# Extra PE ordering edges between the second RWKV group's chunk recurrence and the attention-projection filler GEMMs

A Trainium2 kernel in Tile, reviewed for correctness before it was run.

## The reference

~~~python
import math
import jax, jax.numpy as jnp
from jax import lax
import numpy as np
D_MODEL = 1024
BATCH = 1
SEQ = 512
DEPTH = 1
HEAD_DIM = 64
RWKV_HEADS = 12
RWKV_WIDTH = RWKV_HEADS * HEAD_DIM
DECAY_LORA = 64
ICLR_LORA = 64
GATE_LORA = 128
ATTN_GROUPS = ((128, 1), (512, 4), (2048, 16))
HEADS_PER_GROUP = 4
ATTN_HEADS = HEADS_PER_GROUP * len(ATTN_GROUPS)
ATTN_WIDTH = ATTN_HEADS * HEAD_DIM
ATTN_OUT_WIDTH = HEADS_PER_GROUP * HEAD_DIM
ATTN_BLOCK = 128
ROPE_THETA = 10000.0
D_FF = -(-8 * D_MODEL // (3 * 256)) * 256
SHIFT_WIDTH = 3 * RWKV_WIDTH + DECAY_LORA + ICLR_LORA + GATE_LORA
IN_WIDTH = SHIFT_WIDTH + 3 * ATTN_WIDTH + 2 * D_MODEL
NORM_EPS = 1e-6
GN_EPS = 64e-5
kernel_name = "hybrid_rwkv7_dilated_attn_gated_block"
def _split(t, sizes):
    idx = np.cumsum(sizes)[:-1].tolist()
    return jnp.split(t, idx, axis=-1)
def rms_norm(x, g):
    xf = x.astype(jnp.float32)
    y = xf * lax.rsqrt(jnp.mean(xf * xf, axis=-1, keepdims=True) + NORM_EPS)
    return (y * g.astype(jnp.float32)).astype(x.dtype)
def modulate(h, shift, scale):
    return h * (1.0 + scale[:, None, :]) + shift[:, None, :]
def token_shift(p):
    return jnp.pad(p, ((0, 0), (1, 0), (0, 0)))[:, :-1]
def apply_rope(t, pos):
    half = t.shape[-1] // 2
    inv_freq = ROPE_THETA ** (-jnp.arange(half, dtype=jnp.float32) / half)
    ang = pos.astype(jnp.float32)[:, None] * inv_freq[None, :]
    cos, sin = jnp.cos(ang), jnp.sin(ang)
    tf = t.astype(jnp.float32)
    t1, t2 = tf[..., :half], tf[..., half:]
    return jnp.concatenate([t1 * cos - t2 * sin, t2 * cos + t1 * sin], axis=-1).astype(t.dtype)
def rwkv7_recurrence(r, w, k, v, kk, a):
    B, S, H, N = r.shape
    def step(state, inp):
        r_t, w_t, k_t, v_t, kk_t, a_t = inp
        sa = -jnp.einsum('bhvk,bhk->bhv', state, kk_t)
        state = (state * w_t[:, :, None, :]
                 + sa[..., None] * (kk_t * a_t)[:, :, None, :]
                 + v_t[..., None] * k_t[:, :, None, :])
        y = jnp.einsum('bhvk,bhk->bhv', state, r_t)
        return state, y
    xs = tuple(jnp.moveaxis(t.astype(jnp.float32), 1, 0) for t in (r, w, k, v, kk, a))
    init = jnp.zeros((B, H, N, N), jnp.float32)
    _, ys = lax.scan(step, init, xs)
    return jnp.moveaxis(ys, 0, 1)
def rwkv7_mix(pr, pk, pv, pw, pa, pg, w0, w2, a0, a2, g2, k_k, k_a, r_k, lnx_w, lnx_b, w_a):
    B, S, _ = pr.shape
    f32 = jnp.float32
    heads = lambda t: t.reshape(B, S, RWKV_HEADS, HEAD_DIM)
    wf = (w0 + jnp.tanh(pw) @ w2).astype(f32)
    decay = jnp.exp(-jnp.exp(-jax.nn.softplus(-wf) - 0.5))
    a = jax.nn.sigmoid((a0 + pa @ a2).astype(f32))
    gate = (jax.nn.sigmoid(pg) @ g2).astype(f32)
    kk = heads((pk * k_k).astype(f32))
    kk = kk / jnp.maximum(jnp.linalg.norm(kk, axis=-1, keepdims=True), 1e-12)
    k = pk.astype(f32) * (1.0 + (a - 1.0) * k_a.astype(f32))
    rf, vf = heads(pr.astype(f32)), heads(pv.astype(f32))
    y = rwkv7_recurrence(rf, heads(decay), heads(k), vf, kk, heads(a))
    mean = jnp.mean(y, axis=-1, keepdims=True)
    var = jnp.mean(jnp.square(y - mean), axis=-1, keepdims=True)
    yn = ((y - mean) * lax.rsqrt(var + GN_EPS)).reshape(B, S, RWKV_WIDTH)
    yn = yn * lnx_w.astype(f32) + lnx_b.astype(f32)
    bonus = (jnp.sum(rf * heads(k) * r_k.astype(f32), axis=-1, keepdims=True) * vf).reshape(B, S, RWKV_WIDTH)
    return ((yn + bonus) * gate).astype(pr.dtype) @ w_a
def dilated_window_attn(q, k, v, window, dilation):
    B, H, S, hd = q.shape
    span = window // dilation
    n_prev = -(-span // ATTN_BLOCK)
    chunk = dilation * ATTN_BLOCK
    s_pad = -(-S // chunk) * chunk
    L = s_pad // dilation
    nb = L // ATTN_BLOCK
    def to_blocks(t):
        t = jnp.pad(t, ((0, 0), (0, 0), (0, s_pad - S), (0, 0)))
        t = t.reshape(B, H, L, dilation, hd).transpose(0, 1, 3, 2, 4)
        return t.reshape(B, H, dilation, nb, ATTN_BLOCK, hd)
    def with_prev(t):
        padded = jnp.pad(t, ((0, 0), (0, 0), (0, 0), (n_prev, 0), (0, 0), (0, 0)))
        return jnp.concatenate([padded[:, :, :, i:i + nb] for i in range(n_prev + 1)], axis=4)
    qb, kb, vb = to_blocks(q), to_blocks(k), to_blocks(v)
    kc, vc = with_prev(kb), with_prev(vb)
    s = jnp.einsum('bhrnqd,bhrnkd->bhrnqk', qb, kc, preferred_element_type=jnp.float32)
    s = s * (HEAD_DIM ** -0.5)
    n_keys = (n_prev + 1) * ATTN_BLOCK
    qi = jnp.arange(ATTN_BLOCK)[:, None]
    kj = jnp.arange(n_keys)[None, :]
    dist = qi + n_prev * ATTN_BLOCK - kj
    key_pos = jnp.arange(nb)[:, None, None] * ATTN_BLOCK + kj[None] - n_prev * ATTN_BLOCK
    valid = (dist >= 0) & (dist <= span) & (key_pos >= 0)
    s = jnp.where(valid, s, -jnp.inf)
    lse = jax.nn.logsumexp(s, axis=-1)
    p = jnp.exp(s - lse[..., None])
    o = jnp.einsum('bhrnqk,bhrnkd->bhrnqd', p, vc.astype(jnp.float32))
    o = o.reshape(B, H, dilation, L, hd).transpose(0, 1, 3, 2, 4).reshape(B, H, s_pad, hd)[:, :, :S]
    lse = lse.reshape(B, H, dilation, L).transpose(0, 1, 3, 2).reshape(B, H, s_pad)[:, :, :S]
    return o, lse
def dilated_attention_mix(pq, pk, pv, w_b):
    B, S, _ = pq.shape
    heads = lambda t: t.reshape(B, S, ATTN_HEADS, HEAD_DIM).transpose(0, 2, 1, 3)
    pos = jnp.arange(S)
    q, k, v = apply_rope(heads(pq), pos), apply_rope(heads(pk), pos), heads(pv)
    outs, lses = [], []
    for g, (window, dilation) in enumerate(ATTN_GROUPS):
        sl = slice(g * HEADS_PER_GROUP, (g + 1) * HEADS_PER_GROUP)
        o, l = dilated_window_attn(q[:, sl], k[:, sl], v[:, sl], window, dilation)
        outs.append(o)
        lses.append(l)
    outs = jnp.stack(outs)
    wts = jax.nn.softmax(jnp.stack(lses), axis=0)
    o = jnp.sum(wts[..., None] * outs, axis=0)
    o = o.transpose(0, 2, 1, 3).reshape(B, S, ATTN_OUT_WIDTH).astype(pq.dtype)
    return o @ w_b
def setup_inputs(seed: int = 0) -> dict:
    key = jax.random.key(seed)
    ks = iter(jax.random.split(key, 32))
    f32 = jnp.float32
    nrm = lambda shape, sc: jax.random.normal(next(ks), shape, f32) * sc
    L, D, RW = DEPTH, D_MODEL, RWKV_WIDTH
    return {
        "x": nrm((BATCH, SEQ, D), 1.0),
        "c": nrm((BATCH, D), 1.0),
        "w_ada": nrm((L, D, 6 * D), 0.5 * D ** -0.5),
        "b_ada": nrm((L, 6 * D), 0.02),
        "g_pre_mix": 1.0 + nrm((L, D), 0.05),
        "g_post_mix": 1.0 + nrm((L, D), 0.05),
        "w_in": nrm((L, D, IN_WIDTH), D ** -0.5),
        "mu_shift": jax.random.uniform(next(ks), (L, SHIFT_WIDTH), f32, 0.0, 1.0),
        "w0": jax.random.uniform(next(ks), (L, RW), f32, -5.0, -0.5),
        "w2": nrm((L, DECAY_LORA, RW), 0.1 * DECAY_LORA ** -0.5),
        "a0": nrm((L, RW), 0.5),
        "a2": nrm((L, ICLR_LORA, RW), 0.5 * ICLR_LORA ** -0.5),
        "g2": nrm((L, GATE_LORA, RW), GATE_LORA ** -0.5),
        "k_k": 0.85 + nrm((L, RW), 0.05),
        "k_a": 1.0 + nrm((L, RW), 0.05),
        "r_k": nrm((L, RWKV_HEADS, HEAD_DIM), 0.1),
        "lnx_w": 1.0 + nrm((L, RW), 0.05),
        "lnx_b": nrm((L, RW), 0.02),
        "w_a": nrm((L, RW, D), RW ** -0.5),
        "w_b": nrm((L, ATTN_OUT_WIDTH, D), ATTN_OUT_WIDTH ** -0.5),
        "w_out": nrm((L, D, D), D ** -0.5),
        "g_pre_ffn": 1.0 + nrm((L, D), 0.05),
        "g_post_ffn": 1.0 + nrm((L, D), 0.05),
        "w_ffn_in": nrm((L, D, 2 * D_FF), D ** -0.5),
        "w_ffn_out": nrm((L, D_FF, D), D_FF ** -0.5),
    }
def reference(x, c, w_ada, b_ada, g_pre_mix, g_post_mix, w_in, mu_shift, w0, w2, a0, a2, g2,
              k_k, k_a, r_k, lnx_w, lnx_b, w_a, w_b, w_out, g_pre_ffn, g_post_ffn,
              w_ffn_in, w_ffn_out):
    for i in range(DEPTH):
        mod = jax.nn.silu(c) @ w_ada[i] + b_ada[i]
        shift_m, scale_m, gate_m, shift_f, scale_f, gate_f = jnp.split(mod, 6, axis=-1)
        h = modulate(rms_norm(x, g_pre_mix[i]), shift_m, scale_m)
        p = h @ w_in[i]
        p_shift, pq, pk_att, pv_att, p_ga, p_gb = _split(
            p, [SHIFT_WIDTH, ATTN_WIDTH, ATTN_WIDTH, ATTN_WIDTH, D_MODEL, D_MODEL])
        p_shift = p_shift + mu_shift[i] * (token_shift(p_shift) - p_shift)
        pr, pk, pv, pw, pa, pg = _split(
            p_shift, [RWKV_WIDTH, RWKV_WIDTH, RWKV_WIDTH, DECAY_LORA, ICLR_LORA, GATE_LORA])
        y_a = rwkv7_mix(pr, pk, pv, pw, pa, pg, w0[i], w2[i], a0[i], a2[i], g2[i],
                        k_k[i], k_a[i], r_k[i], lnx_w[i], lnx_b[i], w_a[i])
        y_b = dilated_attention_mix(pq, pk_att, pv_att, w_b[i])
        merged = jax.nn.sigmoid(p_ga) * y_a + jax.nn.sigmoid(p_gb) * y_b
        x = x + gate_m[:, None, :] * rms_norm(merged @ w_out[i], g_post_mix[i])
        h = modulate(rms_norm(x, g_pre_ffn[i]), shift_f, scale_f)
        u, gt = jnp.split(h @ w_ffn_in[i], 2, axis=-1)
        f = (jax.nn.silu(u) * gt) @ w_ffn_out[i]
        x = x + gate_f[:, None, :] * rms_norm(f, g_post_ffn[i])
    return x
_drawn_inputs = setup_inputs
def setup_inputs(seed=0):
    import zlib
    import numpy as np
    out = dict(_drawn_inputs(seed))
    spreads = {}
    factors = {'g_post_mix': 3.384,
     'w2': 8.0,
     'k_k': 3.272,
     'k_a': 2.807,
     'lnx_w': 4.983,
     'lnx_b': 8.0,
     'g_pre_ffn': 2.806,
     'g_post_ffn': 4.11}
    for name, (base, spread) in spreads.items():
        noise = np.random.default_rng([zlib.crc32(name.encode()), seed]).standard_normal(out[name].shape)
        drawn = base * np.exp(spread * noise) if base else spread * noise
        out[name] = __import__('jax').numpy.asarray(drawn.astype(out[name].dtype))
    for name, factor in factors.items():
        out[name] = (out[name] * factor).astype(out[name].dtype)
    return out
~~~

## The kernel before

This version passed the check below.

Parts that the change does not touch are left out, as marked.

~~~python
import math
from contextlib import ExitStack
import numpy as np
import concourse.bass as bass
import concourse.tile as tile
from concourse import mybir
from concourse._compat import with_exitstack
F32 = mybir.dt.float32
F32R = mybir.dt.float32r
AF = mybir.ActivationFunctionType
ALU = mybir.AluOpType
AX = mybir.AxisListType
PSUM = bass.MemoryType.PSUM
DRAM = bass.MemoryType.DRAM
P = 128
D = 1024
S = 512
KT = D // P
NTT = S // P
HD = 64
NPAIR = 6
GP = 3
NCH = 8
C = 64
DFF = 2816
NF = DFF // P
KAPPA = math.exp(-0.5)
NEG = -1.0e30
EPS = 1e-6
GN_EPS = 64e-5
V_MU = 0
V_W0, V_A0, V_KK, V_KA, V_RK, V_LW, V_LB = (20 + 6 * i for i in range(7))
V_BADA = 62
V_GM = 110
V_GF = 118
V_PM = 126
V_PF = 134
NV = 142
C_ID = 0
C_BO = 128
C_MS = 256
C_MI = 320
NC1 = 384
A_COS = 0
A_SIN = 512
A_M0 = 0
A_M2 = 384
NC2 = 1024
NC3 = 512
W_RK = 0
W_ATT = 14
W_GATE = 32
W_B = 48
W_OUT = 50
W_FI = 58
W_FO = W_FI + 2 * NF
NW = W_FO + NF
RK_ORDER = [(a, p) for p in range(6) for a in "vrk" if not (a == "k" and p < 3) and (a, p) != ("r", 0)]
PRI = 1665
AWB = 6
APRI = 6681
XE = [0, 0]
BT = ["bcbccbbcyb", "bcbbbccbyc"]
WT = "bcbcbcbc"
GT = "yc"
SEQ = ["K5 Q2 r2 A1 A1 v0 v2 r1 A1 N0 v1",
       "G1 G2 G4 k5 G5 G3 G7 k3 k4 G6 N1 A1 A1 G8 A1 v3 A1 A1 r3 A1 v4 A1 A1 G0 A1 A1 K3 A1 A1 Q4 A1 r5 A1 r4 v5 G13",
       "V5 V1 V0 V4 V2 K0 V3 Q0 K2 A1 A1 K4 A1 A1 Q1 A1 K1 A1 Q3 A1 Q5",
       "G9 G10 G11 G12 G15 G14"]
JOINTS = [("lora0", "v2", 5), ("gram01", "G4", 6), ("gram02", "k5", 7), ("inv0", "G8", 3),
          ("gram10", "v5", 4), ("inv1", "K0", 1)]
@with_exitstack
def block_kernel(ctx, tc, x, vec, cst, cst2, cst3, crow, ada, win0, lora, wts, wa, out):
    nc = tc.nc
    V, A, G = nc.vector, nc.scalar, nc.gpsimd
    const = ctx.enter_context(tc.tile_pool(name="const", bufs=1))
    wp = ctx.enter_context(tc.tile_pool(name="wp", bufs=2))
    pp = ctx.enter_context(tc.tile_pool(name="pp", bufs=1, space=PSUM))
    NB = {"mm": 3, "b": 2, "c": 2, "y": 1}
    dp = ctx.enter_context(tc.tile_pool(name="dp", bufs=1, space=DRAM))
    cnt = [0]
    def nm(s):
        cnt[0] += 1
        return f"{s}_{cnt[0]}"
    def bank(tag="b"):
        return pp.tile([P, 512], F32, tag=tag, name=nm("ps"), bufs=NB[tag])
    def r32(ap):
        return ap.bitcast(F32)
    def mm(o, l, r, start, stop):
        i = nc.tensor.matmul(o, l, r, start=start, stop=stop)
        if joint[0] is not None:
            joined.setdefault(joint[0], []).append(i)
        return i
    joint, joined, steps = [None], {}, {}
    def ins_of(i):
        return i.ins if hasattr(i, "ins") else i
    def join():
        for name, item, k in JOINTS:
            if name in joined and item in steps:
                for i in joined.pop(name):
                    tc.add_manual_dep(ins_of(i), ins_of(steps[item][k]).name,
                                      mybir.DependencyInfo(mybir.DependencyClass.NoSync, mybir.DependencyReason.DATA), reason="joint")
    def split(hi, lo, src):
        A.copy(hi, src)
        V.tensor_tensor(out=lo, in0=src, in1=r32(hi), op=ALU.subtract)
    def weights(i, pool=None, src=None, n=1024, bufs=None):
        with tc.high_priority():
            raw = wp.tile([P, 1024], F32, tag="raw", name=nm("raw"), bufs=3)[:, 0:n]
            nc.sync.dma_start(raw, wts[i] if src is None else src)
            if pool is None:
                hi = wp.tile([P, 1024], F32R, tag="hi", name=nm("hi"))[:, 0:n]
                lo = wp.tile([P, 1024], F32R, tag="lo", name=nm("lo"))[:, 0:n]
            else:
                hi = pool.tile([P, 1024], F32R, tag="hx", name=nm("hx"), bufs=bufs)
                lo = pool.tile([P, 1024], F32R, tag="lx", name=nm("lx"), bufs=bufs)
            split(hi, lo, raw)
        return hi, lo
    def mm3(o, wh, wl, ah, al, start, stop):
        mm(o, wh, ah, start, False)
        mm(o, wh, al, False, False)
        return mm(o, wl, ah, False, stop)
    vc = const.tile([P, NV], F32, name="vc")
    cs1 = const.tile([P, NC1], F32, name="cs1")
    small = const.tile([P, 64], F32, name="small")
    ident = cs1[:, C_ID:C_ID + P]
    blockones = cs1[:, C_BO:C_BO + P]
    m_gram = cs1[:, C_MS:C_MS + 2 * C]
    scanmask = const.tile([P, 520], mybir.dt.bfloat16, name="scanmask")
    V.memset(scanmask, 1.0)
    V.memset(scanmask[:, 0:520:65], 0.0)
    eps_rms = small[:, 0:1]
    eps_gn = small[:, 1:2]
    V.memset(eps_rms, EPS)
    V.memset(eps_gn, GN_EPS)
    omu = const.tile([P, 20], F32, name="omu")
    oka = const.tile([P, 6], F32, name="oka")
    silur = const.tile([P, D], F32, name="silur")
    modv = const.tile([P, 48], F32, name="modv")
    modf = const.tile([P, 16], F32, name="modf")
    const.tile([P, 40], F32, name="pad_l")
    rpad = ctx.enter_context(tc.tile_pool(name="rpad", bufs=1, side="right"))
    rpad.tile([P, 120], F32, name="pad_r")
    def vcol(base, i):
        return vc[:, base + i:base + i + 1]
    def rstd_of(pool, ss, n, width, eps):
        t = pool.tile([P, width], F32, tag="rstd", name=nm("rstd"), bufs=2)
        A.activation(t, ss, AF.Sqrt, scale=1.0 / n, bias=eps)
        V.reciprocal(t, t)
        return t
    def ada_col(pool, tag, bufs, i, eng):
        aw = pool.tile([P, D], F32, tag=tag, name=nm("aw"), bufs=bufs)
        eng.dma_start(aw, ada[i])
        V.scalar_tensor_tensor(out=aw, in0=aw, scalar=1.0, in1=silur, op0=ALU.mult, op1=ALU.mult, accum_out=modv[:, i:i + 1])
    def ada_comb(q, gbase, comb, banks):
        cols = slice(8 * q, 8 * q + 8)
        V.tensor_tensor(out=modv[:, cols], in0=modv[:, cols], in1=vc[:, V_BADA + 8 * q:V_BADA + 8 * q + 8], op=ALU.add)
        V.tensor_tensor(out=modv[:, cols], in0=modv[:, cols], in1=vc[:, gbase:gbase + 8], op=ALU.mult)
        ps = bank(banks)
        nc.tensor.transpose(ps[0:8, 0:P], modv[:, cols], ident)
        A.copy(comb[0:8, 0:P], ps[0:8, 0:P])
        row = dp.tile([8, P], F32, name=f"row{q}")
        G.dma_start(row, comb[0:8, 0:P])
        G.dma_start(comb, row.rearrange("a b -> (a b)")[None, :].to_broadcast([P, D]))
    lo64, hi64 = slice(0, 64), slice(64, 128)
    d_gate = [dp.tile([P, S], F32, name=f"d_gate{i}") for i in range(16)]
    d_z = [dp.tile([P, S], F32, name=f"d_z{i}") for i in range(6)]
    d_q, d_k, d_v = ([[dp.tile([P, S], F32, name=f"d_{n}{g}{i}") for i in range(2)] for g in range(3)] for n in "qkv")
    phA = ExitStack()
    hp_ = phA.enter_context(tc.tile_pool(name="hp", bufs=1))
    hh = hp_.tile([P, KT, S], F32R, name="hh")
    hl = hp_.tile([P, KT, S], F32R, name="hl")
    gp = phA.enter_context(tc.tile_pool(name="gp", bufs=1))
    phR = ExitStack()
    lp = phR.enter_context(tc.tile_pool(name="lp", bufs=1))
    cs2 = lp.tile([P, NC2], F32, name="cs2")
    lw_h = lp.tile([P, S], F32R, name="lw_h")
    la_h = lp.tile([P, S], F32R, name="la_h")
    lw_l = lp.tile([P, S], F32R, name="lw_l")
    lg_h = lp.tile([P, S], F32R, name="lg_h")
    lg_l = lp.tile([P, S], F32R, name="lg_l")
    def tmp(tag="t", bufs=9):
        pool = gp if tag == "tg" else lp
        return pool.tile([P, S], F32, tag=tag, name=nm("t"), bufs=bufs)
    def shift_evac(ps, ci, dst):
        A.activation(dst, ps, AF.Copy, scale=omu[:, ci:ci + 1])
        V.scalar_tensor_tensor(out=dst[:, 1:S], in0=ps[:, 0:S - 1], scalar=vcol(V_MU, ci), in1=dst[:, 1:S], op0=ALU.mult, op1=ALU.add)
    def gemm_in(i, item=None):
        wh, wl = weights(i)
        ps = bank("mm")
        steps[item] = []
        for k in range(KT):
            w = slice(k * P, (k + 1) * P)
            steps[item].append(mm3(ps, wh[:, w], wl[:, w], hh[:, k, :], hl[:, k, :], k == 0, k == KT - 1))
        return ps
    def perm_view(t):
        return t.rearrange("p (r l) -> p l r", r=4)
    def nat_view(t):
        return t.rearrange("p (l r) -> p l r", r=4)
    def spill_qk(ps, g, hp, dst):
        sh = tmp("tg", 3)[:, 0:S]
        V.stream_shuffle(sh, ps, [i ^ 16 for i in range(32)])
        t1 = tmp("tg", 3)[:, 0:S]
        V.tensor_tensor(out=t1, in0=ps, in1=cs2[:, A_COS:A_COS + S], op=ALU.mult)
        V.tensor_tensor(out=sh, in0=sh, in1=cs2[:, A_SIN:A_SIN + S], op=ALU.mult)
        if g == 0:
            V.tensor_tensor(out=t1, in0=t1, in1=sh, op=ALU.add)
            G.dma_start(dst, t1)
        else:
            o = tmp("tg", 3)[:, 0:S]
            V.tensor_tensor(out=perm_view(o), in0=nat_view(t1), in1=nat_view(sh), op=ALU.add)
            G.dma_start(dst, o)
    pend = []
# ... lines 213 to 233 left out
    with ExitStack() as ph0:
        p0 = ph0.enter_context(tc.tile_pool(name="p0", bufs=1))
        xt = [p0.tile([P, D], F32, name=f"x{i}") for i in range(NTT)]
        ones = p0.tile([1, P], F32, name="ones")
        V.memset(ones, 1.0)
        cr = p0.tile([1, D], F32, name="cr")
# ... lines 240 to 248 left out
        ss = p0.tile([P, 4], F32, name="ss")
# ... lines 250 to 252 left out
        for i in range(NTT):
            junk = p0.tile([P, D], F32, tag="junk", name=nm("junk"), bufs=2)
# ... lines 255 to 265 left out
        bp1 = p0.tile([P, 8], F32, name="bp1")
        V.tensor_scalar(out=bp1, in0=vc[:, V_BADA + 8:V_BADA + 16], scalar1=1.0, scalar2=None, op0=ALU.add)
        acc6 = [bank(t) for t in ("mm", "mm", "mm", "c", "c", "y")]
        xT = p0.tile([P, KT, S], F32, name="xT")
# ... lines 270 to 274 left out
        def stage(j):
            hi = wp.tile([P, 1024], F32R, tag="hi", name=nm("hi"))[:, 0:768]
            lo = wp.tile([P, 1024], F32R, tag="lo", name=nm("lo"))[:, 0:768]
            for q in ((1, 0) if j == 0 else (0, 1)):
                ada_col(p0, "aw", AWB, 8 * q + j, nc.sync)
            raw = wp.tile([P, 1024], F32, tag="raw", name=nm("raw"), bufs=3)[:, 0:768]
# ... lines 281 to 286 left out
            md = p0.tile([P, 2], F32, tag="md", name=nm("md"), bufs=2)
# ... lines 288 to 295 left out
            hf = p0.tile([P, S], F32, tag="hf", name=nm("hf"), bufs=2)
# ... lines 297 to 330 left out
    rp = phR.enter_context(tc.tile_pool(name="rp", bufs=1))
# ... lines 332 to 337 left out
    def key_norm(gi):
        ssq = lp.tile([P, GP, 8], F32, tag="ssq", name=nm("ssq"), bufs=2)
        for p in range(GP):
            pi = gi * GP + p
            k0 = rkv["k", pi]
            sq = tmp("tg", 3)[:, 0:S]
            A.activation(sq, k0, AF.Square, scale=vcol(V_KK, pi))
            pss = bank(BT[gi][0])
            for t in range(NTT):
                mm(pss[:, 2 * t:2 * t + 2], sq[:, t * P:(t + 1) * P], blockones[:, 0:P:64], True, True)
            V.tensor_scalar(out=ssq[:, p, :], in0=pss[:, 0:8], scalar1=1e-24, scalar2=None, op0=ALU.max)
        rnt = lp.tile([P, GP, 8], F32, tag="rnt", name=nm("rnt"), bufs=2)
        A.activation(rnt, ssq, AF.Sqrt)
        V.reciprocal(rnt, rnt)
        rnts[gi] = rnt
    def rwkv_group(gi):
        p0i = gi * GP
        raw = wp.tile([P, 1024], F32, tag="raw", name=nm("raw"), bufs=3)
        nc.sync.dma_start(raw[:, 0:384], lora[gi][:, 0:384])
        uw = lp.tile([P, 384], F32R, tag="uw", name=nm("uw"))
        ua = lp.tile([P, 384], F32R, tag="ua", name=nm("ua"))
        split(uw[lo64], uw[hi64], raw[lo64, 0:384])
        split(ua[hi64], ua[lo64], raw[hi64, 0:384])
        rnt = rnts[gi]
        Sg = [None] * GP
        AR = [None] * GP
        BN = [None] * GP
        bonus = [None] * GP
        UV = rp.tile([P, NCH, 2, GP, HD], F32, tag="UV", name=nm("UV"))
        G.memset(UV[0:64, 0], 0.0)
        dg = rp.tile([P, 32], F32, tag="dg", name=nm("dg"))[:, 0:(NCH - 1) * GP].rearrange("p (c a) -> p c a", a=GP)
        xg = rp.tile([P, 32, 32], F32, tag="yb", name=nm("xg"))
        G.memset(xg[:, :, GP * NCH:32], 0.0)
        scr = []
        for p in range(GP):
            pi = p0i + p
            cols = slice(p * P, (p + 1) * P)
            sgm = rp.tile([P, 2, NCH, 2 * C], F32, tag="Sg", name=nm("Sg"), bufs=3)
            Sg[p] = sgm
            scr.append(sgm.rearrange("p e c t -> p (e c t)"))
            joint[0] = f"lora{gi}"
            ps = bank(BT[gi][1])
            mm(ps, uw[:, cols], lw_h, True, False)
            mm(ps, uw[lo64, cols], lw_l[lo64], False, True)
            sg = scr[p][:, 0:520]
            sgv = sg.rearrange("p (c t) -> p c t", t=65)
            G.memset(sgv[:, :, 0:1], 0.0)
            A.activation(sgv[:, :, 1:65], ps.rearrange("p (c t) -> p c t", t=64), AF.Sigmoid, bias=vcol(V_W0, pi))
            ps = bank(BT[gi][2])
            mm(ps, ua[:, cols], la_h, True, False)
            mm(ps, ua[hi64, cols], lw_l[hi64], False, True)
            joint[0] = None
            A.activation(scr[p][:, 1040:1552], ps, AF.Sigmoid, bias=vcol(V_A0, pi))
        for p in range(GP):
            v = rkv["v", p0i + p]
            pt = bank(BT[gi][5])
            for t in range(NTT):
                nc.tensor.transpose(pt[:, t * P:(t + 1) * P], v[:, t * P:(t + 1) * P], ident)
            ptv = pt.rearrange("p (i e w) -> p i e w", i=NTT, e=2)
            for par in range(2):
                A.copy(UV[64:128, par::2, :, p, :], ptv[64 * par:64 * par + 64])
        for p in range(GP):
            pi = p0i + p
            sg, ep, a = scr[p][:, 0:520], scr[p][:, 520:1040], scr[p][:, 1040:1552]
            sgv = sg.rearrange("p (c t) -> p c t", t=65)
            V.tensor_tensor_scan(out=sg, data0=scanmask, data1=sg, initial=0.0, op0=ALU.mult, op1=ALU.add)
            mid = rp.tile([P, NCH], F32, tag="mid", name=nm("mid"), bufs=2)
            V.tensor_copy(mid, sgv[:, :, 32])
            V.tensor_tensor(out=sgv, in0=sgv, in1=mid[:, :, None].to_broadcast([P, NCH, 65]), op=ALU.subtract)
            dt_ = rp.tile([P, NCH - 1], F32, tag="dt", name=nm("dt"), bufs=2)
            V.tensor_tensor(out=dt_, in0=sgv[:, 0:7, 64], in1=mid[:, 1:8], op=ALU.add)
            em = sg
            A.activation(ep, sg, AF.Exp, scale=-KAPPA)
            A.activation(em, sg, AF.Exp, scale=KAPPA)
            A.activation(dg[:, :, p], dt_, AF.Exp, scale=-KAPPA)
            epv = ep.rearrange("p (c t) -> p c t", t=65)
            emv = em.rearrange("p (c t) -> p c t", t=65)[:, :, 1:65]
            k0 = rkv["k", pi]
            r, v = rkv["r", pi], rkv["v", pi]
            def ch(t):
                return t.rearrange("p (c t) -> p c t", t=64)
            ar = rp.tile([P, NCH, 2 * C], F32, tag="AR", name=nm("AR"), bufs=3)
            bk = rp.tile([P, NCH, 2 * C], F32, tag="BK", name=nm("BK"), bufs=3)
            AR[p] = ar
            prn = bank(BT[gi][3])
            rx = bk.rearrange("p c t -> p (c t)")[:, 0:S]
            A.copy(rx.rearrange("p (a v) -> p a v", v=HD), rnt[:, p, :, None].to_broadcast([P, 8, HD]))
            for t in range(NTT):
                nc.tensor.transpose(prn[:, t * P:(t + 1) * P], rx[:, t * P:(t + 1) * P], ident)
            kk = ar[:, :, C:2 * C]
            V.scalar_tensor_tensor(out=kk, in0=ch(k0), scalar=vcol(V_KK, pi), in1=ch(prn), op0=ALU.mult, op1=ALU.mult)
            V.tensor_tensor(out=ar[:, :, 0:C], in0=kk, in1=epv[:, :, 0:64], op=ALU.mult)
            V.tensor_tensor(out=kk, in0=kk, in1=ch(a), op=ALU.mult)
            V.tensor_tensor(out=bk[:, :, 0:C], in0=kk, in1=emv, op=ALU.mult)
            A.activation(a, a, AF.Identity, scale=vcol(V_KA, pi), bias=oka[:, pi:pi + 1])
            V.tensor_tensor(out=a, in0=a, in1=k0, op=ALU.mult)
            V.tensor_tensor(out=bk[:, :, C:2 * C], in0=ch(a), in1=emv, op=ALU.mult)
            V.tensor_tensor(out=ar[:, :, C:2 * C], in0=ch(r), in1=epv[:, :, 1:65], op=ALU.mult)
            V.scalar_tensor_tensor(out=r, in0=r, scalar=vcol(V_RK, pi), in1=a, op0=ALU.mult, op1=ALU.mult)
            sgm = Sg[p]
            joint[0] = f"gram{gi}{p}"
            for c0 in (0, 4):
                pgr = [bank(BT[gi][6]), bank(BT[gi][7])]
                for c in range(c0, c0 + 4):
                    for e in range(2):
                        rows = slice(64 * e, 64 * e + 64)
                        mm(pgr[e][:, (c - c0) * P:(c - c0 + 1) * P], bk[rows, c, :], ar[rows, c, :], True, True)
                for e in range(2):
                    V.tensor_tensor(out=sgm[:, e, c0:c0 + 4, :], in0=pgr[e].rearrange("p (c t) -> p c t", c=4),
                                    in1=m_gram[:, None, :].to_broadcast([P, 4, 2 * C]), op=ALU.mult)
            joint[0] = None
            for e in range(2):
                for b in range(2):
                    A.copy(xg[64 * e + 32 * b:64 * e + 32 * b + 32, :, p * NCH:(p + 1) * NCH],
                           sgm[32 * b:32 * b + 32, e, :, 32 * b:32 * b + 32].rearrange("p c t -> p t c"))
            BN[p] = bk
            for c0 in (0, 4):
                pt = bank(BT[gi][8 + c0 // 4])
                for c in range(4):
                    nc.tensor.transpose(pt[:, c * P:(c + 1) * P], bk[:, c0 + c, :], ident)
                A.copy(bk[:, c0:c0 + 4, :], pt.rearrange("p (c w) -> p c w", c=4))
        for p in range(GP):
            r, v = rkv["r", p0i + p], rkv["v", p0i + p]
            pbn = bank(BT[gi][4])
            mm(pbn, blockones, r, True, True)
            bo = rp.tile([P, S], F32, tag="bonus", name=nm("bonus"), bufs=3)
            V.tensor_tensor(out=bo, in0=v, in1=pbn, op=ALU.mult)
            bonus[p] = bo
        fU = rp.tile([P, 32, 32], F32, tag="N", name=nm("fU"))
        fT = rp.tile([P, 32, 32], F32, tag="fT", name=nm("fT"))
        fP = rp.tile([P, 384], F32, tag="tn", name=nm("fP"), bufs=2)
        V.transpose(fU, xg)
        G.memset(fT, 0.0)
        G.memset(fT.rearrange("p a b -> p (a b)")[:, 0:1024:33], 1.0)
        for t in range(31):
            n, m = 31 - t, t + 1
            cuts = [(0, n)] if n < 4 else [(0, n // 2), (n // 2, n)]
            prod = [fP[:, a * m:b * m].rearrange("p (a i) -> p a i", a=b - a) for a, b in cuts]
            for (a, b), pv in zip(cuts, prod):
                V.tensor_tensor(out=pv, in0=fU[:, t + 1 + a:t + 1 + b, t, None].to_broadcast([P, b - a, m]),
                                in1=fT[:, t, None, 0:m].to_broadcast([P, b - a, m]), op=ALU.mult)
            for (a, b), pv in zip(cuts, prod):
                rows = fT[:, t + 1 + a:t + 1 + b, 0:m]
                V.tensor_tensor(out=rows, in0=rows, in1=pv, op=ALU.add)
        t1a = rp.tile([32, 2, 32, 32], F32, tag="yb", name=nm("T1"))
        N = rp.tile([P, C, 32], F32, tag="N", name=nm("N"))
        for e in range(2):
            V.transpose(t1a[:, e], fT[64 * e:64 * e + 32].rearrange("k a b -> k b a"))
        V.transpose(N[:, 32:64, :], fT)
        V.transpose(N[:, 0:32, :], fT)
        for e in range(2):
            G.memset(N[64 * e + 32:64 * e + 64, 0:32, :], 0.0)
        Qd = rp.tile([P, 2, NCH, 64], F32, tag="fT", name=nm("Qd"))
        G.memset(Qd[:, 0], 0.0)
        G.memset(Qd[:, 1], 0.0)
        for p in range(GP):
            pq = bank("c")
            joint[0] = f"inv{gi}" if p == 0 else None
            for c in range(NCH):
                for e in range(2):
                    mm(pq[64 * e + 32:64 * e + 64, c * 32:(c + 1) * 32], Sg[p][0:32, e, c, 32:64], t1a[:, e, :, p * NCH + c], True, True)
            joint[0] = None
            qs = Qd[:, p % 2]
            pqv = pq[:, 0:256].rearrange("p (c t) -> p c t", c=NCH)
            A.copy(qs[32:64, :, 0:32], pqv[32:64])
            V.tensor_copy(qs[96:128, :, 32:64], pqv[96:128])
            for e in range(2):
                (A.copy, V.tensor_copy)[XE[e]](Sg[p][0:64, e, :, 0:C], AR[p][64 * e:64 * e + 64, :, 0:C])
            pn = bank("c")
            for c in range(NCH):
                mm(pn[0:64, c * 32:(c + 1) * 32], qs[:, c, :], N[:, 32:64, p * NCH + c], True, True)
            pnv = pn[:, 0:256].rearrange("p (c t) -> p t c", c=NCH)
            A.copy(N[0:32, 32:64, p * NCH:(p + 1) * NCH], pnv[0:32])
            V.tensor_copy(N[64:96, 32:64, p * NCH:(p + 1) * NCH], pnv[32:64])
        yb = rp.tile([P, GP, NTT, 2, HD], F32, tag="yb", name=nm("yb"))
        st = rp.tile([P, NTT, GP, 2], F32, tag="st", name=nm("st"))
        vr = rp.tile([P, NTT, GP, 2], F32, tag="vr", name=nm("vr"))
        H = None
        Hs = []
        for c in range(NCH):
            px = bank("c")
            pxv = px[:, 0:GP * HD].rearrange("p (a v) -> p a v", a=GP)
            for p in range(GP):
                for e in range(2):
                    rows = slice(64 * e, 64 * e + 64)
                    mm(pxv[rows, p, :], Sg[p][:, e, c, 0:C], UV[:, c, e, p, :], True, True)
            xs = rp.tile([P, NCH * 32], F32, tag="xs", name=nm("xs"), bufs=2)[:, 0:GP * HD].rearrange("p (a v) -> p a v", a=GP)
            A.activation(xs, pxv, AF.Copy, scale=-1.0)
            pus = [bank("c"), bank("c")]
            for p in range(GP):
                for e in range(2):
                    rows = slice(64 * e, 64 * e + 64)
                    last_mm[0] = mm(pus[e][rows, p * HD:(p + 1) * HD], N[rows, :, p * NCH + c], xs[rows, p, :], True, True)
            for e in range(2):
                (V.tensor_copy if e else A.copy)(UV[0:64, c, e, :, :], pus[e][64 * e:64 * e + 64, 0:GP * HD].rearrange("p (a v) -> p a v", a=GP))
            if c < NCH - 1:
                ph = bank("c")
                phv = ph[:, 0:GP * HD].rearrange("p (a v) -> p a v", a=GP)
                for p in range(GP):
                    for e in range(2):
                        rows = slice(64 * e, 64 * e + 64)
                        mm(phv[rows, p, :], BN[p][:, c, rows], UV[:, c, e, p, :], True, True)
                Hn = rp.tile([P, GP, HD], F32, tag="H", name=nm("H"), bufs=3)
                db = dg[:, c, :, None].to_broadcast([P, GP, HD])
                if c == 0:
                    V.tensor_tensor(out=Hn, in0=phv, in1=db, op=ALU.mult)
                else:
                    V.tensor_tensor(out=Hn, in0=H, in1=phv, op=ALU.add)
                    V.tensor_tensor(out=Hn, in0=Hn, in1=db, op=ALU.mult)
                V.tensor_copy(UV[0:64, c + 1, 0], Hn[0:64])
                A.copy(UV[0:64, c + 1, 1], Hn[64:128])
            Hs.append(H)
            if c % 2 == 1:
                py = [bank("y"), bank("b")]
                tiles = [(p, par, e) for p in range(GP) for par in range(2) for e in range(2)]
                for p, par, e in tiles:
                    cc, rows = c - 1 + par, slice(64 * e, 64 * e + 64)
                    if cc > 0:
                        mm(py[e][64 * par:64 * par + 64, p * HD:(p + 1) * HD], AR[p][rows, cc, C:2 * C], Hs[cc][rows, p, :], p == 0, False)
                for p, par, e in tiles:
                    cc = c - 1 + par
                    mm(py[e][64 * par:64 * par + 64, p * HD:(p + 1) * HD], Sg[p][:, e, cc, C:2 * C], UV[:, cc, e, p, :], cc == 0 and p == 0, p == GP - 1)
                for e in range(2):
                    A.copy(yb[:, :, c // 2, e, :], py[e][:, 0:GP * HD].rearrange("p (a v) -> p a v", a=GP))
                i = c // 2
                yi = yb[:, :, i]
                V.tensor_reduce(out=st[:, i], in_=yi, axis=AX.X, op=ALU.add)
                V.scalar_tensor_tensor(out=yi, in0=st[:, i, :, :, None].to_broadcast([P, GP, 2, HD]), scalar=-1.0 / HD, in1=yi, op0=ALU.mult, op1=ALU.add)
                sqt = rp.tile([P, 384], F32, tag="tn", name=nm("t"), bufs=2).rearrange("p (a e v) -> p a e v", a=GP, e=2)
                A.activation(sqt, yi, AF.Square)
                V.tensor_reduce(out=vr[:, i], in_=sqt, axis=AX.X, op=ALU.add)
            if c < NCH - 1:
                H = Hn
        raw = wp.tile([P, 1024], F32, tag="raw", name=nm("raw"), bufs=3)
        nc.sync.dma_start(raw[:, 0:384], lora[gi][:, 384:768])
        g_h = lp.tile([P, 384], F32R, tag="g_h", name=nm("g_h"))
        g_l = lp.tile([P, 384], F32R, tag="g_l", name=nm("g_l"))
        split(g_h, g_l, raw[:, 0:384])
        vrf = vr.rearrange("p i a e -> p (i a e)")
        A.activation(vrf, vrf, AF.Sqrt, scale=1.0 / HD, bias=eps_gn)
        V.reciprocal(vrf, vrf)
        for p in range(GP):
            pi = p0i + p
            V.tensor_tensor(out=yb[:, p], in0=yb[:, p], in1=vr[:, :, p, :, None].to_broadcast([P, NTT, 2, HD]), op=ALU.mult)
            pt = bank(GT[0])
            for i in range(NTT):
                nc.tensor.transpose(pt[:, i * P:(i + 1) * P], yb[:, p, i].rearrange("p e v -> p (e v)"), ident)
            z = bonus[p]
            V.scalar_tensor_tensor(out=z, in0=pt, scalar=vcol(V_LW, pi), in1=bonus[p], op0=ALU.mult, op1=ALU.add)
            pg = bank(GT[1])
            cols_g = slice(p * P, (p + 1) * P)
            mm3(pg, g_h[:, cols_g], g_l[:, cols_g], lg_h, lg_l, True, True)
            V.scalar_tensor_tensor(out=z, in0=z, scalar=vcol(V_LB, pi), in1=pg, op0=ALU.add, op1=ALU.mult)
            G.dma_start(d_z[pi], z)
    def gate_tile(i):
        ps = filler(W_GATE + i, f"G{i}")
        g = tmp("tg", 3)[:, 0:S]
        A.activation(g, ps, AF.Sigmoid)
        G.dma_start(d_gate[i], g)
    last_mm = [None]
    def run(seq):
        for item in seq.split():
            kind, n = item[0], int(item[1:])
            if kind in "rkv":
                rkv_tile(kind, n)
            elif kind == "G":
                gate_tile(n)
            elif kind == "N":
                key_norm(n)
            elif kind == "V":
                spill_v(filler(W_ATT + (n // 2) * 6 + 4 + n % 2, item), n // 2, d_v[n // 2][n % 2])
            elif kind == "Q":
                spill_qk(filler(W_ATT + (n // 2) * 6 + n % 2, item), n // 2, n % 2, d_q[n // 2][n % 2])
            elif kind == "K":
                spill_qk(filler(W_ATT + (n // 2) * 6 + 2 + n % 2, item), n // 2, n % 2, d_k[n // 2][n % 2])
            elif kind == "A":
                for _ in range(n):
                    with tc.high_priority(APRI):
                        ada_col(wp, "raw", 3, ada_next[0], nc.sync)
                    ada_next[0] += 1
        flush()
        join()
    run(SEQ[0])
    with tc.high_priority(PRI):
        rwkv_group(0)
    run(SEQ[1])
    with tc.high_priority(PRI):
        rwkv_group(1)
    run(SEQ[2])
    phR.close()
    phZ = ExitStack()
    zp = phZ.enter_context(tc.tile_pool(name="zp", bufs=1, side="right"))
    zh = zp.tile([P, 8, S], F32R, name="zh")
    zl = zp.tile([P, 8, S], F32R, name="zl")
    phAtt = ExitStack()
    ap_ = phAtt.enter_context(tc.tile_pool(name="ap", bufs=1))
    cs3 = ap_.tile([P, NC3], F32, name="cs3")
    nc.scalar.dma_start(cs3, cst3)
    qT = [[ap_.tile([P, S], F32, name=f"q{g}{i}") for i in range(2)] for g in range(3)]
    kT = [[ap_.tile([P, S], F32, name=f"k{g}{i}") for i in range(2)] for g in range(3)]
    VN = [ap_.tile([P, NTT, 2, 192], F32, name=f"VN{g}") for g in range(3)]
    for g in range(3):
        G.memset(VN[g][:, :, :, 64:128], 1.0)
        for hp in range(2):
            for q in range(2):
                G.dma_start(VN[g][:, :, hp, 128 * q:128 * q + 64], d_v[g][hp].rearrange("p (t a b) -> p t a b", t=NTT, a=2)[:, :, q, :])
    for hp in range(2):
        for g in range(3):
            nc.scalar.dma_start(qT[g][hp], d_q[g][hp])
            nc.scalar.dma_start(kT[g][hp], d_k[g][hp])
    mxs = ap_.tile([P, 12, 4], F32, name="mxs")
    Ss = [ap_.tile([P, 1920], F32, tag="S", name=nm("S"), bufs=4) for _ in range(4)]
    for hp in range(2):
        js = (2 * hp, 2 * hp + 1)
        heads = [slice(0, 64), slice(64, 128)]
        def scores(g, cuts):
            bs = [bank("b"), bank("c")]
            for o, q, k in cuts:
                for e in range(2):
                    mm(bs[e][:, o], qT[g][hp][heads[e], q], kT[g][hp][heads[e], k], True, True)
            return bs
        def cut(a, b):
            return slice(a * P, b * P)
        for e, b0 in enumerate(scores(0, [(cut(0, 1), cut(0, 1), cut(0, 1)), (cut(1, 3), cut(1, 2), cut(0, 2))])):
            V.scalar_tensor_tensor(out=Ss[js[e]][:, 0:384], in0=b0[:, 0:384], scalar=0.125, in1=cs3[:, A_M0:A_M0 + 384], op0=ALU.mult, op1=ALU.add)
        for e, b1 in enumerate(scores(0, [(cut(0, 2), cut(2, 3), cut(1, 3)), (cut(2, 4), cut(3, 4), cut(2, 4))])):
            V.scalar_tensor_tensor(out=Ss[js[e]][:, 384:896].rearrange("p (a b) -> p a b", a=2), in0=b1.rearrange("p (a b) -> p a b", a=2), scalar=0.125,
                                   in1=cs3[:, None, A_M0 + 128:A_M0 + 384].to_broadcast([P, 2, 256]), op0=ALU.mult, op1=ALU.add)
# ... lines 666 to 679 left out
    r1 = ap_.tile([4, S], F32, name="r1")
    Mn = ap_.tile([4, S], F32, name="Mn")
# ... lines 682 to 688 left out
    negM = ap_.tile([P, 8, 4], F32, name="negM")
    V.tensor_scalar(out=negM.rearrange("p a b -> p (a b)"), in0=pb[:, 0:32], scalar1=-1.0, scalar2=None, op0=ALU.mult)
    for hp in range(2):
        pos = []
        for e in range(2):
# ... lines 694 to 703 left out
            for blk in range(4):
# ... lines 705 to 709 left out
                ptS = ap_.tile([P, 512], F32, tag="PT", name=nm("PT"), bufs=4)
# ... lines 711 to 733 left out
        den = ap_.tile([P, S], F32, tag="den", name=nm("den"))
# ... lines 735 to 737 left out
        oo = ap_.tile([P, S], F32, tag="oo", name=nm("oo"))
# ... lines 739 to 741 left out
    for i in range(6):
        zt = ap_.tile([P, S], F32, tag="zt", name=nm("zt"), bufs=2)
# ... lines 744 to 749 left out
    xp = ctx.enter_context(tc.tile_pool(name="xp", bufs=1))
    comb_f = xp.tile([P, D], F32, name="comb_f")
    x2 = [xp.tile([P, D], F32, name=f"x2_{i}") for i in range(NTT)]
    phO = ExitStack()
    mp = phO.enter_context(tc.tile_pool(name="mp", bufs=1))
    mh = mp.tile([P, KT, S], F32R, name="mh")
    ml = mp.tile([P, KT, S], F32R, name="ml")
    comb_m = mp.tile([P, D], F32, name="comb_m")
# ... lines 758 to 760 left out
    with ExitStack() as phY:
        yp = phY.enter_context(tc.tile_pool(name="yp", bufs=1))
        wbs = [weights(W_B + h, yp, bufs=2) for h in range(2)]
        for ct in range(KT):
            ga = yp.tile([P, S], F32, tag="ga", name=nm("ga"), bufs=4)
            gb = yp.tile([P, S], F32, tag="gb", name=nm("gb"), bufs=4)
# ... lines 767 to 786 left out
    h2p = phH.enter_context(tc.tile_pool(name="h2p", bufs=1, side="right"))
    h2h = h2p.tile([P, KT, S], F32R, name="h2h")
    h2l = h2p.tile([P, KT, S], F32R, name="h2l")
    op_ = phO.enter_context(tc.tile_pool(name="op", bufs=1))
    op_.tile([P, 80], F32, name="pad_o")
    ow = phO.enter_context(tc.tile_pool(name="ow", bufs=6))
# ... lines 793 to 809 left out
    def post_norm(pool, acc, comb, res, dst, out_rows=None):
        ss = pool.tile([P, 2], F32, tag="ss2", name=nm("ss2"), bufs=2)
        us = []
        for h in range(2):
            jk = pool.tile([P, 512], F32, tag="jk", name=nm("jk"), bufs=2)
            A.activation(jk, acc[h], AF.Square, accum_out=ss[:, h:h + 1])
            u = pool.tile([P, 512], F32, tag="pn", name=nm("pn"), bufs=4)
# ... lines 817 to 826 left out
    for i, acc in natural_gemm(W_OUT, KT, mh, ml, 4, ow):
        post_norm(op_, acc, comb_m, x2[i], x2[i])
        s1 = op_.tile([P, 1], F32, tag="s1", name=nm("s1"), bufs=2)
        xn = op_.tile([P, D], F32, tag="xn", name=nm("xn"), bufs=2)
# ... lines 831 to 834 left out
        if i % 2 == 1:
            t0 = (i - 1) * P
            for j2 in range(KT // 2):
# ... lines 838 to 842 left out
                for jj in range(2):
                    j = 2 * j2 + jj
                    hf = op_.tile([P, 256], F32, tag="hf2", name=nm("hf2"), bufs=2)
# ... lines 846 to 861 left out
    fp = ctx.enter_context(tc.tile_pool(name="fp", bufs=1))
    fh = fp.tile([P, NF, S], F32R, name="fh")
    fl = fp.tile([P, NF, S], F32R, name="fl")
    def ffn_evac(i, pu, pg):
        u = fp.tile([P, S], F32, tag="u", name=nm("u"), bufs=3)
# ... lines 867 to 871 left out
    ep_ = ctx.enter_context(tc.tile_pool(name="ep", bufs=1))
# ... lines 873 to 882 left out
    fo = ctx.enter_context(tc.tile_pool(name="fo", bufs=4, side="right"))
    for i, acc in natural_gemm(W_FO, NF, fh, fl, 4, fo):
        ot = ep_.tile([P, D], F32, tag="aw2", name=nm("ot"), bufs=3)
# ... lines 886 to 949 left out
def kernel(**inputs):
# ... lines 951 to 957 left out
    for n, a in arrays.items():
        feeds[f"in_{n}_dram"] = a
        args[n] = nc.dram_tensor(f"in_{n}_dram", a.shape, _mybir.dt.from_np(a.dtype), kind="ExternalInput").ap()
    o = nc.dram_tensor("out_0_dram", (S, D), _mybir.dt.float32, kind="ExternalOutput").ap()
# ... lines 962 to 966 left out
~~~

## The change

The chunk recurrence of the second RWKV group shares the PE with filler GEMMs for the attention projections. The change tags the opening matmuls of each chunk (the `px` products) and adds `JOINTS` entries that place chunks 1 to 7 of that group behind chosen k-steps of `Q0`, `K2`, `K4`, `Q1` and `K1`. The filler steps then run as compact blocks, with each chunk's small matmuls issued together after them. No arithmetic, tile or buffer changes.

~~~diff
--- before.py
+++ after.py
@@ -67,9 +67,11 @@
        "G1 G2 G4 k5 G5 G3 G7 k3 k4 G6 N1 A1 A1 G8 A1 v3 A1 A1 r3 A1 v4 A1 A1 G0 A1 A1 K3 A1 A1 Q4 A1 r5 A1 r4 v5 G13",
        "V5 V1 V0 V4 V2 K0 V3 Q0 K2 A1 A1 K4 A1 A1 Q1 A1 K1 A1 Q3 A1 Q5",
        "G9 G10 G11 G12 G15 G14"]
 JOINTS = [("lora0", "v2", 5), ("gram01", "G4", 6), ("gram02", "k5", 7), ("inv0", "G8", 3),
-          ("gram10", "v5", 4), ("inv1", "K0", 1)]
+          ("gram10", "v5", 4), ("inv1", "K0", 1),
+          ("chunk11", "Q0", 1), ("chunk12", "Q0", 7), ("chunk13", "K2", 5), ("chunk14", "K4", 3), ("chunk15", "Q1", 2),
+          ("chunk16", "K1", 0), ("chunk17", "K1", 6)]
 @with_exitstack
 def block_kernel(ctx, tc, x, vec, cst, cst2, cst3, crow, ada, win0, lora, wts, wa, out):
     nc = tc.nc
     V, A, G = nc.vector, nc.scalar, nc.gpsimd
@@ -515,13 +517,15 @@
         H = None
         Hs = []
         for c in range(NCH):
             px = bank("c")
+            joint[0] = f"chunk{gi}{c}"
             pxv = px[:, 0:GP * HD].rearrange("p (a v) -> p a v", a=GP)
             for p in range(GP):
                 for e in range(2):
                     rows = slice(64 * e, 64 * e + 64)
                     mm(pxv[rows, p, :], Sg[p][:, e, c, 0:C], UV[:, c, e, p, :], True, True)
+            joint[0] = None
             xs = rp.tile([P, NCH * 32], F32, tag="xs", name=nm("xs"), bufs=2)[:, 0:GP * HD].rearrange("p (a v) -> p a v", a=GP)
             A.activation(xs, pxv, AF.Copy, scale=-1.0)
             pus = [bank("c"), bank("c")]
             for p in range(GP):
~~~

## The check

The check is the build for the chip, then a run in the instruction-level simulator with its race detector on. The run must end, and the outputs must be finite and agree with the reference within bounds. The ways it can end:

A. it passes
B. a data race: two accesses to the same memory (SBUF, PSUM or DRAM) that nothing orders, a PSUM bank conflict among them
C. a semaphore race: a wait that different increments can meet, or an increment or clear that is not ordered with a wait and can change what the wait sees
D. deadlock or hang: instructions wait on each other for ever, whether the build finds the cycle, the simulator stops, or the run times out
E. NaN or inf turns up in an output or on the way
F. wrong values: finite, but they differ from the reference by more than the check allows
G. a read of memory that was never written or still holds another tile's data, or an access out of bounds
H. the build refuses the kernel: no space, an operand or instruction that the hardware rules do not allow, or a check of the builder such as low-precision accumulation
I. the chip stops the program with an error

## The review, before the run

The change adds only order. `joint[0] = f"chunk{gi}{c}"` makes `mm` collect the six `px` matmuls of a chunk. `join()` then gives each a `NoSync` edge to `steps[item][k]`. Both ends are matmuls on the PE, so program order is enough and no semaphore is involved. The real risk is a cycle: a chunk waits for a filler step that itself needs something only a later part of group 1 releases.

**Names and indices.** Group 1 produces `chunk10` to `chunk17`, and the table names 11 to 17. Group 0 produces `chunk00` to `chunk07`, which match no entry and stay unused in `joined`. `Q0`, `K2`, `K4`, `Q1` and `K1` each occur once, all in `SEQ[2]`. `steps[item]` has KT = 8 entries, so the largest index, 7, is valid. The edges are made at the end of `run(SEQ[2])`, when both ends exist. An edge to a matmul traced later is not new, since `("inv1", "K0", 1)` already has that form.

**Scope of the tag.** Only the `px` loop lies between setting the tag and `joint[0] = None`. No filler or `mm3` call is caught, so no step depends on itself.

**Monotone order.** Counted from `Q0` step 0, the targets are steps 1, 7, 13, 19, 26, 32 and 38. Chunks and targets both increase, so the new edges do not contradict each other or the earlier `inv1` edge.

**PSUM slots.** `px`, `pus` and `ph` use tag `c`; `py` uses `y` and `b`. `gemm_in` uses `bank("mm")`, with three buffers. A `px` bank held while waiting cannot block a Q or K GEMM. `K1` needs earlier `mm` banks evacuated, and `spill_qk` evacuates with `cs2` and `tg` tiles, none of which belongs to the chunk loop.

**SBUF slots.**
- `hi` and `lo` (two buffers) are released by the filler matmuls themselves.
- In `spill_qk`, `tg` (three buffers) is released by its own `tensor_tensor` operations and the spill DMA. `K2`, `K4` and similar items need `sh`, `t1` and `o`, exactly three.
- `raw` (three buffers) is shared. Group 1's second `raw`, for `lora[gi][:, 384:768]`, precedes the `SEQ[2]` weights in tag order although it is written after the chunk loop. Its DMA and `split` read nothing from the chunks. `g_h` and `g_l` wait only for group 0's gate matmuls, so that tile can drain early.
- The `A1` items use `raw`, `silur` and `modv`, which are also free of group 1.

**Least trusted place.** `spill_v`, `filler` and `flush` are not shown. V is stored with tokens on partitions, so `spill_v` probably transposes through a PSUM bank. If that bank were `b`, `c` or `y`, its first write would come after group 1's tiles of that tag. In an in-place version, three `tg` tiles could then fill, and `V4`, `V2` and `K0` would hold the three `mm` banks. `K0` step 1 would still run, but `V3` and `Q0` would be stuck and `chunk11` would close a cycle.

Against this, a version that takes a second `tg` tile per V would already have blocked `K0` and deadlocked on the old `inv1` edge. The targets are spaced 6, 6, 6, 7, 6 and 6 steps apart, which looks like positions taken from a schedule where these GEMMs already ran between the chunks. The natural choice for the transposes is the filler's own `mm` bank, which closes the cycle question.

**`last_mm`.** It records the `pus` matmuls and its use is hidden. If every filler depended on it, the old `inv0`→`G8` and `inv1`→`K0` edges would already be cyclic.

**Data and numerics.** Every `px` matmul keeps start and stop true and the same operands. The dependencies from `UV` and `Sg` writes, and the bank tracking around `xs`, are unchanged. Writes to one `py` bank stay serialised, so the accumulation flags keep their order. No uninitialised read, bounds or dtype question arises.

Chances: A 0.84, B 0.01, C 0.01, D 0.10, E 0.005, F 0.015, G 0.01, H 0.005, I 0.005.

Forecast: A

## The result

The version passed the check.

## An earlier try

An earlier version of this change deadlocked:

~~~text
DeadlockException: Deadlock detected!
Tile UV_408_2576 (needed by I-2577, InstMemset from kernel.py::371) is waiting for a slot of tag 'UV' of pool 'rp' (bufs=1); all of that tag's slots are held by UV_138_866.
Tile Sg_411_2581 (needed by I-2585, InstMemset from kernel.py::388) is waiting for a slot of tag 'Sg' of pool 'rp' (bufs=3); all of that tag's slots are held by Sg_141_871, Sg_144_881, Sg_147_891.
Tile t_338_2179 (needed by I-2180, InstActivation from kernel.py::601) is waiting for a slot of tag 'tg' of pool 'gp' (bufs=3); all of that tag's slots are held by t_325_2115, t_327_2123, t_329_2131.
Tile Qd_467_2974 (needed by I-2975, InstMemset from kernel.py::495) is waiting for a slot of tag 'fT' of pool 'rp' (bufs=1); all of that tag's slots are held by fT_463_2843.
Tile xg_410_2579 (needed by I-2580, InstMemset from kernel.py::374) is waiting for a slot of tag 'yb' of pool 'rp' (bufs=1); all of that tag's slots are held by yb_204_1363.
Tile ps_379_2393 (needed by I-2394, InstMatmult from kernel.py::94) is waiting for a slot of tag 'mm' of pool 'pp' (bufs=3); all of that tag's slots are held by ps_337_2154, ps_363_2308, ps_370_2348.
[cut]
~~~

From that version to this one:

~~~diff
--- before.py
+++ after.py
@@ -63,20 +63,18 @@
 BT = ["bcbccbbcyb", "bcbbbccbyc"]
 WT = "bcbcbcbc"
 GT = "yc"
 SEQ = ["K5 Q2 r2 A1 A1 v0 v2 r1 A1 N0 v1",
        "G1 G2 G4 k5 G5 G3 G7 k3 k4 G6 N1 A1 A1 G8 A1 v3 A1 A1 r3 A1 v4 A1 A1 G0 A1 A1 K3 A1 A1 Q4 A1 r5 A1 r4 v5 G13",
        "V5 V1 V0 V4 V2 K0 V3 Q0 K2 A1 A1 K4 A1 A1 Q1 A1 K1 A1 Q3 A1 Q5",
        "G9 G10 G11 G12 G15 G14"]
 JOINTS = [("lora0", "v2", 5), ("gram01", "G4", 6), ("gram02", "k5", 7), ("inv0", "G8", 3),
           ("gram10", "v5", 4), ("inv1", "K0", 1),
-          ("chunk01", "r3", 7), ("chunk02", "v4", 5), ("chunk03", "G0", 4), ("chunk04", "K3", 3), ("chunk05", "Q4", 2),
-          ("chunk06", "r5", 1), ("chunk07", "r5", 7),
           ("chunk11", "Q0", 1), ("chunk12", "Q0", 7), ("chunk13", "K2", 5), ("chunk14", "K4", 3), ("chunk15", "Q1", 2),
           ("chunk16", "K1", 0), ("chunk17", "K1", 6)]
 @with_exitstack
 def block_kernel(ctx, tc, x, vec, cst, cst2, cst3, crow, ada, win0, lora, wts, wa, out):
     nc = tc.nc
     V, A, G = nc.vector, nc.scalar, nc.gpsimd
     const = ctx.enter_context(tc.tile_pool(name="const", bufs=1))
     wp = ctx.enter_context(tc.tile_pool(name="wp", bufs=2))
     pp = ctx.enter_context(tc.tile_pool(name="pp", bufs=1, space=PSUM))
~~~

## Which parts matter

Each of these was run through the same check:

- the change without its part at lines 71 to 71 (from `("gram10", "v5", 4), ("inv1", "K0", 1)]`) of the kernel before: passed the check
- the change without its part at lines 519 to 519 (from `pxv = px[:, 0:GP * HD].rearrange("p (a v) -> p a v", a=GP)`) of the kernel before: passed the check
- the change without its part at lines 524 to 524 (from `xs = rp.tile([P, NCH * 32], F32, tag="xs", name=nm("xs"), bufs=2)[:, 0`) of the kernel before: deadlocked ("DeadlockException: Deadlock detected! / Tile hi_557_3560 (needed by I-3562, InstTensorCopy from kernel.py::106) is waiting for a slot of tag 'hi' of pool 'wp' (bufs=2); all of that tag's slots are held by hi_545_3486, hi_550_3519. / Tile raw_577_3681 (needed by I-3682, InstDMACopy from kernel.py::111) is waiting for a slot of tag 'raw' of pool 'wp' (bufs=3); all of that tag's slots are held by raw_556_3558, raw_563_3599, raw_570_3640.")

## Why

The change adds only order among PE instructions. `mm` gathers a chunk's six `px` matmuls under `joint[0] = f"chunk{gi}{c}"`, and `join()` gives each a `NoSync` edge to `steps[item][k]`. Operands, flags and tiles are unchanged. Two runs agree with this. Without the table entries the kernel passes, and without the tagging (the part at line 519) it also passes, because `if name in joined` then skips the entries. The risk that remains is a cycle: a chunk waiting for a filler step that can run only after a later part of the same group.

**The earlier try shows such a cycle in group 0.** It also carried entries up to `("chunk07", "r5", 7)`. The tile numbers can be counted from `nm` calls.
- `key_norm(1)` (item `N1`) makes `ssq`, then `sq` and a bank in turn, so t_325, t_327 and t_329 are its three `sq` tiles. They fill tag `tg`.
- After `rnt` (331) and two `A1` tiles (332, 333), `G8` takes raw, hi and lo (334 to 336), bank ps_337 and `g` = t_338. That is the waiter for `tg`, so `G8` keeps an `mm` bank.
- ps_363 is the bank of `G0`. Its `g`, two `A1` tiles and three weight tiles lead to ps_370, the bank of `K3`. Three `tg` tiles, two `A1` tiles and three weight tiles lead to ps_379, the bank of `Q4`.

In code order `rwkv_group(0)` comes first, then `N1`, `G8`, `G0`, `K3` and `Q4`. The `sq` tiles are read by matmuls into `pss = bank(BT[gi][0])`, which is tag `b` for group 1. Group 0 writes `py = [bank("y"), bank("b")]` earlier in code, so `pss` must follow the `b` bank of its trip c=7. The first products into that bank use `Hs[6]`, made in trip c=5.

`("chunk05", "Q4", 2)` held trip c=5 for `Q4`. `Q4` waited for an `mm` bank, `G8` kept one for want of `tg`, and `tg` waited for `pss`, which is behind trip c=7. The group 1 waiters on `UV`, `Sg` and `yb` are consequences: they need tiles that group 0 still holds. Dropping the group 0 entries gave the version that passes.

**Group 1 has no such path.** `SEQ[2]` contains only `V`, `K`, `Q` and `A1` items, with no `N`. The visible parts use `bank("mm")`, `hi`, `lo`, `raw`, `tg`, `cs2` and modulation data, none released by the chunk loop. Group 1's late `raw` tile comes before these weights in code, but its load and `split` read nothing from the chunks. The targets rise with the chunks: counted from `Q0`, they are filler steps 1, 7, 13, 19, 26, 32 and 38.

**Closing the tag is essential.** Without `joint[0] = None` the build deadlocks. `joint[0]` then stays `chunk17` after the last trip, so group 1's `pg` products and the matmuls that `SEQ[2]` issues through `mm` are collected and made to wait for `K1` step 6.

Counting from Qd_467 of the other log, since `nm` does not depend on the table: six banks to 473, `yb`, `st`, `vr` to 476, 58 names in the chunk loop to 534, `raw`, `g_h`, `g_l` to 537, and six banks to 543. So hi_545 belongs to `V5`. By spacing, hi_550 and hi_557 are most likely `V1` and `V0`. `V5` and `V1` hold both `hi` slots while waiting for `K1`, whose own weights queue behind them.

**Not settled.** The earlier message is cut before any waiter on `b`, so that link comes from the code. `filler`, `rkv_tile`, `spill_v` and `flush` are hidden. Group 0 edges for chunks 1 to 4 alone were not run. No run shows whether the new order saves time.

## On a chip

The simulator pass shows nothing about whether the edges shorten the kernel on a chip. The edges add no wait and rely on PE program order; the Trainium skill, page "TensorE: Matmul & The Clock Gate", states that matmuls start and complete in order and only weight loads are pulled ahead.

## The review in hindsight

The forecast was right, and D was rightly named as the main alternative. Two steps decided it: "A `px` bank held while waiting cannot block a Q or K GEMM", together with the per-tag walk over `mm`, `tg`, `hi`, `lo` and `raw`, and "No filler or `mm3` call is caught, so no step depends on itself". The run without `joint[0] = None` confirms that the second point carries weight.

One step was weak. On `spill_v` the review wrote "The natural choice for the transposes is the filler's own `mm` bank, which closes the cycle question." That is a guess about hidden code, not a closure.

The review looked for an item between the chunks that needs tag `b`, `c` or `y`. It did not mention the visible one, which its verdict on group 1 did not need. `key_norm` holds all three `tg` tiles until its `b` banks arrive, and `BT[1][0]` is `b`. Noting that `N1` stands in `SEQ[1]` and that `SEQ[2]` has no `N` would have shown from printed lines one path that can close a cycle for group 0 and is absent for group 1.

## What to carry to other kernels

When adding order-only edges from a recurrence to filler work, follow each target back through every slot it needs, including slots held by other fillers, and ask whether any of them waits for a bank whose tag order lies behind a later trip of that recurrence. Edges of the same kind can pass in one group and deadlock in another when an unrelated item between the recurrence and its targets holds slots that the targets need. When instructions are collected through a shared flag, check that the flag is cleared right after the intended ones, since a leaked tag can make later work wait on itself.
